# Two transformer-style blocks with gated mixing, attention, recurrent state and feed-forward

A Trainium2 kernel in Tile, and a series of changes to it. Each change is traced through the code, then its result is given.

Most weights arrive by DMA through `Stream`, which splits each `"w"` item into an F32R high part on the scalar engine and a low part on the vector engine, so that `gemm` sums high and low products on the tensor engine into PSUM banks. Most large SBUF tiles come from `Slots`, a list of 41 tags handed out by `take` and returned by `give`; PSUM banks are handed out the same way. The code order is fixed by Python: `at` queues a closure for a later tick and `tick`, called inside the projection loops, runs what is due, so attention, gate and norm work is woven between projections. Dependencies between engines follow from the order in which tiles are written and read. `block1` mixes and feeds forward, `between_blocks` normalises, `block2` runs attention and a chunked recurrent state, and `ffn2` finishes.

## The inputs

The reference program's inputs, by name, type and shape:

~~~text
x: float32 [1, 512, 1024]
norm_mix_g: float32 [1, 1024]
w_in: float32 [1, 1024, 7168]
b_gate: float32 [1, 2048]
norm_v_g: float32 [1, 1024]
w_s: float32 [1, 8, 128, 128]
b_s: float32 [1, 8, 128]
conv_w: float32 [1, 3, 1024]
w_proj_a: float32 [1, 1024, 1024]
w_proj_b: float32 [1, 1024, 1024]
w_out: float32 [1, 1024, 1024]
norm_ff_g: float32 [1, 1024]
w_ff1: float32 [1, 1024, 4096]
w_ff2: float32 [1, 4096, 1024]
norm_final_g: float32 [1024]
c_2: float32 [1, 1024]
w_ada_2: float32 [1, 1024, 6144]
b_ada_2: float32 [1, 6144]
g_norm1_2: float32 [1, 1024]
w_in_2: float32 [1, 1024, 3088]
w_fg2_2: float32 [1, 16, 256]
b_fg2_2: float32 [1, 256]
g_gla_out_2: float32 [1, 512]
w_out_2: float32 [1, 1024, 1024]
g_norm2_2: float32 [1, 1024]
w_up_2: float32 [1, 1024, 5632]
w_conv_2: float32 [1, 3, 5632]
b_conv_2: float32 [1, 5632]
w_down_2: float32 [1, 2816, 1024]
g_final_2: float32 [1024]
~~~

## The kernel

This version passes the check below. Parts that the changes do not touch are left out, as marked.

~~~python
from contextlib import ExitStack
import numpy as np
import concourse.bass as bass
import concourse.tile as tile
from concourse import masks, mybir
from concourse._compat import with_exitstack
F32 = mybir.dt.float32
F32R = mybir.dt.float32r
BF16 = mybir.dt.bfloat16
AF = mybir.ActivationFunctionType
ALU = mybir.AluOpType
T = 512
HT = 256
KT = 8
EPS = 1e-6
NEG = -1e30
SLOTS = 41
NH = 6
HALVES = (slice(0, HT), slice(HT, T))
VECS = [
    ("norm_mix_g", 8), ("b_gate", 16), ("norm_v_g", 8), ("conv_w", 24), ("norm_ff_g", 8),
    ("norm_final_g", 8), ("b_ada_2", 48), ("g_norm1_2", 8), ("b_fg2_2", 2),
    ("g_gla_out_2", 4), ("g_norm2_2", 8), ("w_conv_2", 132), ("b_conv_2", 44), ("g_final_2", 8),
]
VOFF = {}
# ... lines 26 to 29 left out
NV = _o
class Slots:
    def __init__(self, pool, prefix, n):
        self.pool = pool
        self.avail = [f"{prefix}{i}" for i in range(n)]
        self.tag = {}
    def take(self, shape, dt, name):
        tag = self.avail.pop(0)
        t = self.pool.tile(list(shape), dt, tag=tag, name=name)
        self.tag[id(t)] = (tag, t)
        return t
    def give(self, *tiles):
        for t in tiles:
            self.avail.append(self.tag.pop(id(t))[0])
class Stream:
    def __init__(self, k, items, ahead_dma=4, ahead_split=4, reserve=5):
        self.k = k
        self.items = items
# ... lines 48 to 56 left out
    def _dma(self):
        kind, ap, info = self.items[self.n_dma]
        t = self.k.slots.take([128, ap.shape[-1]], F32, "raw")
        self.k.nc.sync.dma_start(out=t, in_=ap)
        self.raw[self.n_dma] = t
        self.n_dma += 1
    def _high(self):
        while True:
            i = self.n_split
            kind, ap, info = self.items[i]
            while self.n_dma <= i:
                self._dma()
            raw = self.raw.pop(i)
            k = self.k
            self.n_split += 1
# ... lines 72 to 75 left out
        n = ap.shape[-1]
        hi = k.slots.take([128, n], F32R, "hi")
        lo = k.slots.take([128, n], F32R, "lo")
        k.nc.scalar.activation(out=hi, in_=raw, func=AF.Copy)
        self.half.append((i, raw, hi, lo))
    def _low(self):
        i, raw, hi, lo = self.half.pop(0)
        self.k.nc.vector.tensor_tensor(out=lo, in0=raw, in1=hi.bitcast(F32), op=ALU.subtract)
        self.parts[i] = (hi, lo)
        self.k.slots.give(raw)
    def load_ahead(self, n=None):
        while (
            self.n_dma < min(self.n_split + (n or self.ahead_dma), len(self.items))
            and len(self.k.slots.avail) > self.reserve
        ):
            self._dma()
    def work_ahead(self):
        while len(self.parts) < self.ahead_split:
            if self.n_split < len(self.items) and len(self.k.slots.avail) >= self.reserve + 2:
                self._high()
                self.load_ahead()
                if len(self.half) > 1:
                    self._low()
            else:
                if self.half and self.n_split == len(self.items):
                    self._low()
                break
    def split_one(self):
        self._high()
        self._low()
    def next(self):
        i = self.pos
        while self.items[i][0] != "w":
            i += 1
        while i not in self.parts:
            if not self.half:
                self._high()
            self._low()
        self.pos = i + 1
        w = self.parts.pop(i)
        self.load_ahead()
        self.work_ahead()
        return w
    def done(self, w):
        self.k.slots.give(*w)
        self.load_ahead()
class Kern:
    def __init__(self, ctx, tc, d, out):
# ... lines 124 to 127 left out
        P = lambda name, bufs, **kw: ctx.enter_context(tc.tile_pool(name=name, bufs=bufs, **kw))
# ... lines 129 to 136 left out
    def at(self, delay, fn, late=0):
        self.seq += 1
        self.due.append((self.now + delay, late, self.seq, fn))
    def tick(self):
        self.now += 1
        while True:
            ready = [e for e in self.due if e[0] <= self.now]
            if not ready:
                return
            e = min(ready, key=lambda e: e[:3])
            self.due.remove(e)
            e[3]()
    def drain(self):
        while self.due:
            self.tick()
    def tmp(self, n=T):
        t = self.tp.tile([128, T], F32, tag="tmp", name="tmp")
        return t if n == T else t[:, 0:n]
    def bank(self):
        return self.banks.take([128, T], F32, "mm")
    def pf(self, *ps):
        self.banks.give(*ps)
    def pair(self, dt=F32R, name="act"):
        return self.slots.take([128, 2, T], dt, name)
    def v(self, name, k):
        o = VOFF[name] + k
        return self.vec[:, o:o + 1]
    def split_act(self, src, dst, t=slice(0, T)):
        nc = self.nc
        nc.scalar.activation(out=dst[:, 0, t], in_=src, func=AF.Copy)
        nc.vector.tensor_tensor(
            out=dst[:, 1, t], in0=src, in1=dst[:, 0, t].bitcast(F32), op=ALU.subtract
        )
    def gemm(self, acts, ps, w, t=slice(0, T), ks=None, first=True, last=True):
        nc = self.nc
        hi, lo = w
        ks = list(range(len(acts))) if ks is None else ks
        full = t.stop - t.start == T
        for n, k in enumerate(ks):
# ... lines 176 to 182 left out
            if full and n == 3 and len(ks) > 4:
                self.tick()
    def proj(self, acts):
        w = self.stream.next()
        ps = self.bank()
        self.gemm(acts, ps, w)
        self.stream.done(w)
        return ps
    def proj_halves(self, acts, n, consume, whole=False):
        W, PS = [], []
        for hf in range(2):
            for i in range(n):
                if hf == 0:
                    W.append(self.stream.next())
                if whole:
                    if hf == 0:
                        PS.append(self.bank())
                    ps = PS[i]
                else:
                    ps = self.bank()
                self.gemm(acts, ps[:, HALVES[hf]], W[i], t=HALVES[hf])
                if hf == 1:
                    self.stream.done(W[i])
                if not whole:
                    consume(i, hf, ps)
                elif hf == 1:
                    consume(i, ps)
                self.tick()
    def proj_n(self, acts, ncol, consume):
        nc = self.nc
        for c in range(ncol):
            W = []
            for hf in range(2):
                banks = [self.bank() for _ in range(2)]
                for kp in range(4):
                    if hf == 0:
                        W.append(self.stream.next())
                    hi, lo = W[kp]
                    for kk in range(2):
                        k = kp * 2 + kk
                        a = acts[k]
                        cs = slice(kk * 512, (kk + 1) * 512)
                        for j in range(2):
                            t = slice(hf * HT + j * 128, hf * HT + (j + 1) * 128)
                            b = banks[j]
                            nc.tensor.matmul(out=b, lhsT=a[:, 0, t], rhs=hi[:, cs], start=(k == 0), stop=False)
                            nc.tensor.matmul(out=b, lhsT=a[:, 0, t], rhs=lo[:, cs], start=False, stop=False)
                            nc.tensor.matmul(out=b, lhsT=a[:, 1, t], rhs=hi[:, cs], start=False, stop=(k == KT - 1))
                    if hf == 1:
                        self.stream.done(W[kp])
                    if kp < 3:
                        self.tick()
                consume(c, hf, banks)
                self.tick()
    def acc_new(self, n):
        both = self.slots.take([128, 2, T], F32, "acc")
        self.acc_tile = both
        self.accs = [both[:, i, :] for i in range(n)]
    def sq_acc(self, src, first, t=slice(0, T), gain=None, last=False):
        nc = self.nc
        for acc, g in zip(self.accs, [1.0, gain]):
            if first:
                nc.scalar.activation(out=acc[:, t], in_=src, func=AF.Square, scale=g)
            else:
                s = self.tmp(t.stop - t.start)
                nc.scalar.activation(out=s, in_=src, func=AF.Square, scale=g)
                eng = nc.vector if last else nc.gpsimd
                eng.tensor_tensor(out=acc[:, t], in0=acc[:, t], in1=s, op=ALU.add)
# ... lines 251 to 261 left out
    def small(self, n, name):
        return self.sp.tile([128, n], F32, tag=name, name=name)
    def power(self, src, n, width):
# ... lines 265 to 269 left out
        return r
    def bcast(self, cols):
        nc = self.nc
        ps = self.bank()
        for j, c in enumerate(cols):
            nc.tensor.matmul(
                out=ps[:, j * 128:(j + 1) * 128], lhsT=c.to_broadcast([128, 128]),
                rhs=self.ident, start=True, stop=True,
            )
        return ps
    def rstd_cols(self, hf):
        sums = self.token_sums(self.accs[:1], (2 * hf, 2 * hf + 1))
        r = self.power(sums[:, 0:2], 2, 1024)
        self.pf(sums)
        return [r[:, 0:1], r[:, 1:2]]
    def scaled(self, H, hf, cols, gain, bias):
        nc = self.nc
        rb = self.bcast(cols)
        t = HALVES[hf]
        low = []
        for k in range(KT):
            s = self.tmp(HT)
            nc.vector.scalar_tensor_tensor(
                out=s, in0=self.X[:, k, t], scalar=gain(k), in1=rb[:, 0:HT], op0=ALU.mult, op1=ALU.mult
            )
            if len(H) <= k:
                H.append(self.pair())
            h = H[k]
            b = bias(k)
            nc.scalar.activation(out=h[:, 0, t], in_=s, func=AF.Identity, bias=b)
            low.append((h, s, b))
            if k >= 2:
                self.low_part(t, *low.pop(0))
        for e in low:
            self.low_part(t, *e)
        self.pf(rb)
    def low_part(self, t, h, s, b):
        self.nc.vector.scalar_tensor_tensor(
            out=h[:, 1, t], in0=s, scalar=b, in1=h[:, 0, t].bitcast(F32), op0=ALU.add, op1=ALU.subtract
        )
    def ada_piece(self, raw, n):
        nc = self.nc
        junk = self.tp.tile([128, 1024], F32, tag="junk", name="junk", bufs=1)
# ... lines 313 to 334 left out
    def m(self, j, k):
        return self.mod[:, j * 8 + k:j * 8 + k + 1]
    def setup(self):
        nc, d, c = self.nc, self.d, self.const
        self.vec = c.tile([128, NV], F32, name="vec")
        self.X = c.tile([128, KT, T], F32, name="x")
# ... lines 341 to 348 left out
        self.ones = c.tile([128, 1], F32, name="ones")
        nc.gpsimd.memset(self.ones, 1.0)
        self.mhalf = c.tile([128, 1], F32, name="mhalf")
        nc.gpsimd.memset(self.mhalf, -0.5)
        self.ident = c.tile([128, 128], F32, name="ident")
        masks.make_identity(nc, self.ident)
        self.identb = c.tile([128, 128], BF16, name="identb")
# ... lines 356 to 361 left out
        self.maskb = c.tile([128, 128], BF16, name="maskb")
        nc.gpsimd.tensor_copy(out=self.maskb, in_=mk)
        self.fg2 = c.tile([128, 256], F32R, name="fg2")
        self.mod = c.tile([128, 48], F32, name="mod")
    def late_setup(self):
        nc, d = self.nc, self.d
        self.wst = self.slots.take([128, 8, 128], F32, "wst")
        nc.gpsimd.dma_start(out=self.wst, in_=d["wst"])
        self.bsb = self.slots.take([128, 8, 128], F32, "bsb")
        nc.gpsimd.dma_start(
            out=self.bsb,
            in_=d["bs"].rearrange("g i -> (g i)").partition_broadcast(128).rearrange("p (g i) -> p g i", i=128),
        )
        self.csilu = self.slots.take([128, 1024], F32, "csilu")
        nc.gpsimd.dma_start(out=self.csilu, in_=d["c"].rearrange("o n -> (o n)").partition_broadcast(128))
        raw = self.tmp(256)
        nc.gpsimd.dma_start(out=raw, in_=d["fg2"])
        nc.gpsimd.tensor_copy(out=self.fg2, in_=raw)
        low = self.fg2[64:128, :]
        nc.gpsimd.tensor_tensor(out=low, in0=raw[64:128, :], in1=low.bitcast(F32), op=ALU.subtract)
        nc.gpsimd.memset(self.wst[64:128, :, 0:64], 0.0)
    def block1(self):
        nc = self.nc
        X = self.X
        XG = [self.pair() for _ in range(KT)]
        g = lambda k: self.v("norm_mix_g", k)
        def gained(hf, ks=range(KT)):
            t = HALVES[hf]
            for k in ks:
                x = X[:, k, t]
                nc.scalar.activation(out=XG[k][:, 0, t], in_=x, func=AF.Copy, scale=g(k))
                nc.vector.scalar_tensor_tensor(
                    out=XG[k][:, 1, t], in0=x, scalar=g(k), in1=XG[k][:, 0, t].bitcast(F32),
                    op0=ALU.mult, op1=ALU.subtract,
                )
        R = []
        def sums(hf):
            t = HALVES[hf]
            for k in range(KT):
                self.sq_acc(X[:, k, t], k == 0, t, last=True)
            self.at(3, lambda: R.extend(self.rstd_cols(hf)))
        H = []
        def whole():
            rb = self.bcast(R)
            for k in range(KT):
                self.at(k // 2, lambda k=k: h_tile(k, rb))
        def h_tile(k, rb):
            s = self.tmp()
            nc.vector.scalar_tensor_tensor(
                out=s, in0=X[:, k, :], scalar=g(k), in1=rb, op0=ALU.mult, op1=ALU.mult
            )
            h = self.pair()
            self.split_act(s, h)
            H.append(h)
            if k == KT - 1:
                self.pf(rb)
                self.slots.give(self.acc_tile)
        self.acc_new(1)
        gained(0, range(4))
        self.stream.split_one()
        gained(0, range(4, 8))
        self.stream.ahead_split = 1
        self.at(2, lambda: gained(1, range(4)))
        self.at(3, lambda: gained(1, range(4, 8)))
        self.at(3, lambda: sums(0))
        self.at(3, lambda: setattr(self.stream, "ahead_split", 4))
        self.at(5, lambda: sums(1))
        self.at(10, whole)
        self.at(14, self.late_setup)
        V = {}
        vts = [self.slots.take([128, 2, T], F32, "vg") for _ in range(4)]
        ss = self.small(8, "ss")
        def v_out(c, hf, banks):
            if c == 0:
                self.at(4, lambda: v_gelu(c, hf, banks))
            else:
                v_gelu(c, hf, banks)
        def v_gelu(c, hf, banks):
            for j in range(2):
                n = hf * 2 + j
                t = vts[n][:, c, :]
                nc.scalar.activation(out=t, in_=banks[j], func=AF.Gelu, scale=R[n])
                junk = self.tmp()
                nc.scalar.activation(out=junk, in_=t, func=AF.Square, accum_out=ss[:, c * 4 + n:c * 4 + n + 1])
                V[n, c] = t
            self.pf(*banks)
        self.proj_n(XG, 2, v_out)
        self.slots.give(*XG)
        U = {}
        def emit_u(g):
            ps = self.proj(H)
            t = self.tmp()
            nc.scalar.activation(out=t, in_=ps, func=AF.Gelu)
            self.pf(ps)
            U[g] = t
        def vnorm():
            s4 = self.small(4, "s4")
            nc.vector.tensor_tensor(out=s4, in0=ss[:, 0:4], in1=ss[:, 4:8], op=ALU.add)
            rs = self.power(s4, 4, 1024)
            for c in range(2):
                for j in range(4):
                    nc.vector.tensor_scalar_mul(V[j, c], V[j, c], rs[:, j:j + 1])
        A = []
        def emit_gate(g):
            ps = self.bank()
            c, o = divmod(g, 4)
            for n in range(4):
                nc.tensor.matmul(
                    out=ps[:, n * 128:(n + 1) * 128], lhsT=V[n, c][:, o * 128:(o + 1) * 128],
                    rhs=self.wst[:, g, :], start=True, stop=True,
                )
            t = self.tmp()
            nc.vector.scalar_tensor_tensor(
                out=t.rearrange("p (n i) -> p n i", i=128), in0=ps.rearrange("p (n i) -> p n i", i=128),
                scalar=self.v("norm_v_g", g),
                in1=self.bsb[:, g, :].unsqueeze(1).to_broadcast([128, 4, 128]), op0=ALU.mult, op1=ALU.add,
            )
            self.pf(ps)
            nc.vector.tensor_tensor(out=t, in0=t, in1=U.pop(g), op=ALU.mult)
            a = self.pair()
            self.split_act(t, a)
            A.append(a)
        emit_u(0)
        vnorm()
        self.tick()
        emit_u(1)
        self.tick()
        for g in range(8):
            emit_gate(g)
            if g + 2 < 8:
                emit_u(g + 2)
                self.tick()
        self.slots.give(self.wst, self.bsb, *vts)
        nc.scalar.activation(out=self.csilu, in_=self.csilu, func=AF.Silu)
        def gated(inp, bias):
            ps = self.proj(H)
            s = self.tmp()
            nc.scalar.activation(out=s, in_=ps, func=AF.Sigmoid, bias=bias)
            self.pf(ps)
            self.tick()
            return s, self.proj(inp)
        D, dts = [], []
        for i in range(8):
            s, ps = gated(A, self.v("b_gate", i))
            if i % 2 == 0:
                dts.append(self.pair(F32, "da"))
            t = dts[-1][:, i % 2, :]
            nc.vector.tensor_tensor(out=t, in0=s, in1=ps, op=ALU.mult)
# ... lines 510 to 514 left out
        for i in range(8):
            ps = self.proj(H)
            cg = self.tmp()
            nc.scalar.activation(out=cg, in_=ps, func=AF.Copy)
            self.pf(ps)
            self.tick()
# ... lines 521 to 540 left out
        M = []
# ... lines 542 to 553 left out
        XG = []
# ... lines 555 to 580 left out
            def put():
                rb = self.bcast([ms[:, j:j + 1] for j in range(4)])
                nc.vector.tensor_copy(out=r2, in_=rb)
                self.pf(rb)
            self.at(2, put)
        self.at(2, ff_scale)
        for grp in range(4):
            Z = []
            for f in range(8):
                ps = self.proj(XG)
                t = self.tmp()
                nc.scalar.activation(out=t, in_=ps, func=AF.Relu)
                nc.vector.tensor_tensor(out=t, in0=t, in1=ps, op=ALU.mult)
                self.pf(ps)
                z = self.pair()
                self.split_act(t, z)
                Z.append(z)
                self.tick()
            def add(i, ps, t=slice(0, T)):
                s = self.tmp(t.stop - t.start)
                nc.vector.tensor_tensor(out=s, in0=ps[:, t], in1=r2[:, t], op=ALU.mult)
                self.pf(ps)
                x = X[:, i, t]
                nc.vector.tensor_tensor(out=x, in0=x, in1=s, op=ALU.add)
            if grp < 3:
                for i in range(8):
                    add(i, self.proj(Z))
                    self.tick()
                self.slots.give(*Z)
        self.slots.give(*XG)
        self.acc_new(2)
        for i in range(8 - NH):
            add(i, self.proj(Z))
            self.sq_acc(X[:, i, :], i == 0, gain=self.v("norm_final_g", i))
            self.tick()
        H2 = []
        def add_half(n, hf, ps):
            i = 8 - NH + n
            t = HALVES[hf]
            add(i, ps, t)
            self.sq_acc(X[:, i, t], False, t, self.v("norm_final_g", i), last=n >= NH - 2)
            if n == NH - 1:
                self.at(2, lambda: self.between_blocks(H2, hf))
        self.proj_halves(Z, NH, add_half)
        self.slots.give(*Z, r2)
        return H2
    def between_blocks(self, H, hf):
        nc = self.nc
        sums = self.token_sums(self.accs, (2 * hf, 2 * hf + 1))
        ms = self.small(4, "ms8")
        nc.vector.tensor_scalar(
            out=ms[:, 0:2], in0=sums[:, 0:2], scalar1=1.0 / 1024, scalar2=EPS, op0=ALU.mult, op1=ALU.add
        )
        nc.vector.tensor_scalar_mul(ms[:, 2:4], sums[:, 2:4], 1.0 / 1024)
        self.pf(sums)
        nc.vector.scalar_tensor_tensor(
            out=ms[:, 2:4], in0=ms[:, 0:2], scalar=EPS, in1=ms[:, 2:4], op0=ALU.mult, op1=ALU.add
        )
        r = self.small(4, "r4")
        mh = self.mhalf.to_broadcast([128, 2])
        nc.gpsimd.tensor_tensor(out=r[:, 2:4], in0=ms[:, 2:4], in1=mh, op=ALU.pow)
        nc.gpsimd.tensor_tensor(out=r[:, 0:2], in0=ms[:, 0:2], in1=mh, op=ALU.pow)
        def put():
            self.scaled(H, hf, [r[:, 2:3], r[:, 3:4]], lambda k: self.m(1, k), lambda k: self.m(0, k))
            self.at(12, lambda: own(0, []))
        def own(k0, rb):
            if k0 == 0:
                rb.append(self.bcast([r[:, 0:1], r[:, 1:2]]))
            for k in range(k0, k0 + 2):
                x = self.X[:, k, HALVES[hf]]
                nc.vector.scalar_tensor_tensor(
                    out=x, in0=x, scalar=self.v("norm_final_g", k), in1=rb[0][:, 0:HT], op0=ALU.mult, op1=ALU.mult
                )
            if k0 + 2 < KT:
                self.at(1, lambda: own(k0 + 2, rb))
            else:
                self.pf(*rb)
        self.at(1, put)
        if hf == 1:
            self.slots.give(self.acc_tile)
    def att_start(self):
        self.att = [(p, qb) for p in range(4) for qb in range(4)]
        self.at(1, self.att_next)
    def att_next(self):
        if not self.att:
            return
        if self.att[0][0] not in self.QK:
            self.at(1, self.att_next)
            return
        p, qb = self.att.pop(0)
        nc = self.nc
        q, k, kl = self.QK[p]
        nk = (qb + 1) * 128
        nw = max(nk, 256)
        Z = [self.bank() for _ in range(2)]
        for h in range(2):
            s = slice(h * 64, h * 64 + 64)
            t = slice(qb * 128, nk)
            nc.tensor.matmul(out=Z[h][:, 0:nw], lhsT=q[:, h, t], rhs=k[:, h, 0:nw], start=True, stop=False)
            nc.tensor.matmul(out=Z[h][:, 0:nw], lhsT=q[s, h, t], rhs=kl[s, 0:nw], start=False, stop=False)
            nc.tensor.matmul(
                out=Z[h][:, nk - 128:nk], lhsT=self.identb, rhs=self.maskb, start=False, stop=True
            )
        if qb == 3:
            self.slots.give(q, k)
            if p % 2:
                self.slots.give(self.KL.pop(0))
        at = self.pair(F32, "att")
        a = [at[:, h, 0:nk] for h in range(2)]
        z = [Z[h][:, 0:nk] for h in range(2)]
        for h in range(2):
            nc.scalar.activation(out=a[h], in_=z[h], func=AF.Abs)
        for h in range(2):
            nc.scalar.activation(out=a[h], in_=a[h], func=AF.Exp, scale=-1.0)
        for h in range(2):
            nc.scalar.activation(out=a[h], in_=a[h], func=AF.Ln, bias=1.0)
        def logs():
            ct = self.pair(F32, "cum")
            c = ct[:, :, 0:nk]
            for h in range(2):
                nc.vector.scalar_tensor_tensor(out=a[h], in0=z[h], scalar=0.0, in1=a[h], op0=ALU.max, op1=ALU.add)
            for h in range(2):
                nc.vector.tensor_tensor_scan(
                    out=c[:, h, ::-1], data0=self.ones.to_broadcast([128, nk]), data1=a[h][:, ::-1],
                    initial=0.0, op0=ALU.mult, op1=ALU.add,
                )
            for h in range(2):
                nc.vector.tensor_tensor(out=c[:, h, :], in0=z[h], in1=c[:, h, :], op=ALU.subtract)
                self.pf(Z[h])
            self.slots.give(at)
            self.at(1, lambda: weights(ct, c))
        def weights(ct, c):
            nc.scalar.activation(out=c, in_=c, func=AF.Exp)
            self.at(0, self.att_next)
            self.at(1, lambda: turn(ct, c), 1)
        def turn(ct, c):
            W = []
            for h in range(2):
# ... lines 719 to 722 left out
                if h == 0:
                    nc.vector.tensor_copy(out=w[:, 0:nk], in_=tr[:, 0:nk])
                else:
                    nc.scalar.activation(out=w[:, 0:nk], in_=tr[:, 0:nk], func=AF.Copy)
                self.pf(tr)
                W.append(w)
            self.slots.give(ct)
            self.at(2, lambda: pv(W))
        def pv(W):
            if qb == 0:
                self.pv = self.bank()
            for h in range(2):
                for b in range(qb + 1):
                    nc.tensor.matmul(
                        out=self.pv[h * 64:h * 64 + 64, qb * 128:(qb + 1) * 128],
                        lhsT=self.SV[b][:, p * 128 + h * 64:p * 128 + h * 64 + 64],
                        rhs=W[h][:, b * 128:(b + 1) * 128], start=(b == 0), stop=(b == qb),
                    )
            if qb == 3:
                m = self.pair()
                self.split_act(self.pv, m)
                self.pf(self.pv)
                self.MIX[p] = m
        self.at(1, logs)
    def gate_factor(self, acts):
        nc = self.nc
        w = self.stream.next()
        hi, lo = w
        turns = lambda t: t.rearrange("p (k g two c) -> p (k g) two c", two=2, c=16, g=4)[:, :, 1, :]
        nc.vector.tensor_copy(out=turns(hi), in_=turns(lo).bitcast(F32))
        ps = self.bank()
        for k in range(KT):
            for j in range(2):
                nc.tensor.matmul(
                    out=ps, lhsT=hi[:, k * 128:(k + 1) * 128], rhs=acts[k][:, j, :],
                    start=(k + j == 0), stop=(k + j == KT),
                )
        self.stream.done(w)
        gf = self.pair(F32R, "gf")
        nc.scalar.activation(out=gf[:, 0, :], in_=ps, func=AF.Copy)
        for g in (1, 3):
            r = slice(g * 32, g * 32 + 32)
            a = gf[r, 0, :]
            nc.vector.tensor_tensor(out=a, in0=ps[r, :], in1=a.bitcast(F32), op=ALU.subtract)
        self.pf(ps)
        return gf
    def block2(self, H):
        nc = self.nc
        X = self.X
        self.QK, self.MIX = {}, {}
        svt = [self.pair(F32, "sv") for _ in range(2)]
        self.SV = [svt[j // 2][:, j % 2, :] for j in range(4)]
        def put(dst):
            def f(c, hf, banks):
                for j in range(2):
                    (nc.scalar.copy if j else nc.vector.tensor_copy)(out=dst[hf * 2 + j], in_=banks[j])
                self.pf(*banks)
            return f
        self.proj_n(H, 1, put(self.SV))
        nc.scalar.preload_act_table_set("natural_log_exp_and_others")
        self.KL = []
        up, dn = slice(0, 64), slice(64, 128)
        def emit_qk(p):
            q = self.pair(F32R, "q")
            k = self.pair(F32R, "k")
            if p % 2 == 0:
                self.KL.append(self.pair(F32R, "kl"))
            kl = self.KL[-1][:, p % 2, :]
            ps = self.proj(H)
            for h, (a, b) in enumerate(((up, dn), (dn, up))):
                nc.scalar.activation(out=q[a, h, :], in_=ps[a, :], func=AF.Copy, scale=0.125)
                nc.vector.scalar_tensor_tensor(
                    out=q[b, h, :], in0=ps[a, :], scalar=0.125, in1=q[a, h, :].bitcast(F32),
                    op0=ALU.mult, op1=ALU.subtract,
                )
            self.pf(ps)
            self.tick()
            ps = self.proj(H)
            nc.scalar.activation(out=k[:, 0, :], in_=ps, func=AF.Copy)
            nc.vector.tensor_tensor(out=kl, in0=ps, in1=k[:, 0, :].bitcast(F32), op=ALU.subtract)
            self.pf(ps)
            nc.gpsimd.tensor_copy(out=k[dn, 1, :], in_=k[dn, 0, :].bitcast(F32))
            nc.gpsimd.tensor_copy(out=k[up, 1, :], in_=k[dn, 0, :].bitcast(F32))
            nc.gpsimd.tensor_copy(out=k[dn, 0, :], in_=k[up, 0, :].bitcast(F32))
            self.QK[p] = q, k, kl
            self.tick()
        emit_qk(0)
        self.att_start()
        gf = self.gate_factor(H)
        reset = self.slots.take([128, T], F32, "reset")
        nc.gpsimd.memset(reset, 1.0)
        nc.gpsimd.memset(reset.rearrange("p (c t) -> p c t", t=64)[:, :, 0:1], 0.0)
        cum = self.pair(F32, "gcum")
        dec = self.sp.tile([128, 2, 8], F32, tag="dec", name="dec")
        def gate1(i):
            ps = self.bank()
            nc.tensor.matmul(out=ps, lhsT=self.fg2[:, i * 128:(i + 1) * 128], rhs=gf[:, 0, :], start=True, stop=True)
            b = self.v("b_fg2_2", i)
            y = self.tmp()
            a = cum[:, i, :]
            nc.vector.tensor_scalar(out=y, in0=ps, scalar1=b, scalar2=0.0, op0=ALU.add, op1=ALU.min)
            nc.scalar.activation(out=a, in_=ps, func=AF.Abs, bias=b)
            self.pf(ps)
            nc.scalar.activation(out=a, in_=a, func=AF.Exp, scale=-1.0)
            nc.scalar.activation(out=a, in_=a, func=AF.Ln, bias=1.0)
            self.at(1, lambda: gate2(i, y))
        def gate2(i, y):
            cu = cum[:, i, :]
            nc.vector.tensor_tensor(out=y, in0=y, in1=cu, op=ALU.subtract)
            nc.vector.tensor_tensor_scan(
                out=cu, data0=reset, data1=y, initial=0.0, op0=ALU.mult, op1=ALU.add
            )
            c3 = cu.rearrange("p (c t) -> p c t", t=64)
            nc.scalar.activation(out=dec[:, i, :].unsqueeze(2), in_=c3[:, :, 63:64], func=AF.Exp, scale=1.0 / 16)
            y3 = y.rearrange("p (c t) -> p c t", t=64)
            nc.vector.tensor_tensor(
                out=y3, in0=c3[:, :, 63:64].to_broadcast([128, 8, 64]), in1=c3, op=ALU.subtract
            )
            nc.scalar.activation(out=cu, in_=y, func=AF.Exp, scale=1.0 / 16)
            if i == 1:
                self.slots.give(reset, gf)
        self.at(2, lambda: gate1(0))
        self.at(5, lambda: gate1(1))
        self.tick()
        emit_qk(1)
        emit_qk(2)
        kn = self.pair(F32, "kn")
        def turn_k(i):
            tr = self.bank()
            for b in range(4):
                nc.tensor.transpose(tr[:, b * 128:(b + 1) * 128], cum[:, i, b * 128:(b + 1) * 128], self.ident)
            nc.scalar.copy(out=kn[:, i, :], in_=tr)
            self.pf(tr)
            if i == 1:
                self.slots.give(cum)
        for i in range(2):
            ps = self.proj(H)
            kd = cum[:, i, :]
            nc.vector.tensor_tensor(out=kd, in0=kd, in1=ps, op=ALU.mult)
            self.pf(ps)
            self.at(2, lambda i=i: turn_k(i))
            self.tick()
        emit_qk(3)
        gvt = [self.pair(F32, "gv") for _ in range(2)]
        GV = [gvt[j // 2][:, j % 2, :] for j in range(4)]
        self.proj_n(H, 1, put(GV))
        S = [self.slots.take([128, 8, 128], F32, "state") for _ in range(2)]
        def states(i, par, banks):
            b_ = self.bank()
            banks.append(b_)
            s = slice(par * 64, par * 64 + 64)
            for b in range(4):
                for h in range(2):
                    nc.tensor.matmul(
                        out=b_[h * 64:h * 64 + 64, b * 128:(b + 1) * 128],
                        lhsT=kn[s, i, b * 128 + h * 64:b * 128 + h * 64 + 64],
                        rhs=GV[b][s, (i * 2 + h) * 128:(i * 2 + h + 1) * 128], start=True, stop=True,
                    )
            if par == 0:
                self.at(1, lambda: states(i, 1, banks))
                return
            for c in range(8):
                src = banks[c % 2][:, (c // 2) * 128:(c // 2 + 1) * 128]
                if c == 0:
                    nc.vector.tensor_copy(out=S[i][:, c, :], in_=src)
                else:
                    nc.vector.scalar_tensor_tensor(
                        out=S[i][:, c, :], in0=S[i][:, c - 1, :], scalar=dec[:, i, c:c + 1], in1=src,
                        op0=ALU.mult, op1=ALU.add,
                    )
            self.pf(*banks)
            if i == 1:
                self.slots.give(kn, *gvt)
# ... lines 896 to 901 left out
        O = []
        SQ = []
        def outs(hd):
            i, h = divmod(hd, 2)
            if h == 0:
                O.append(self.pair(F32, "o"))
                SQ.append(self.pair(F32, "sq"))
            ps = self.bank()
            for n in range(4):
                c = h * 4 + n
                nc.tensor.matmul(
                    out=ps[:, n * 128:(n + 1) * 128], lhsT=S[i][:, c, :], rhs=gq[i][:, c, :, :],
                    start=True, stop=True,
                )
            src = ps.rearrange("p (n h t) -> p h n t", n=4, h=2)
            t = slice(h * HT, h * HT + HT)
            nc.vector.tensor_copy(out=O[i][:, :, t].rearrange("p h (n t) -> p h n t", t=64), in_=src)
            nc.scalar.activation(
                out=SQ[i][:, :, t].rearrange("p h (n t) -> p h n t", t=64), in_=src, func=AF.Square
            )
            self.pf(ps)
            if hd == 3:
                self.slots.give(*gq, *S)
                self.at(2, norm1)
        R = []
# ... lines 927 to 933 left out
        def norm2(i):
            rb = self.bcast([R[0][:, 4 * i + j:4 * i + j + 1] for j in range(4)])
            o = O[i // 2][:, i % 2, :]
            nc.vector.scalar_tensor_tensor(
                out=o, in0=o, scalar=self.v("g_gla_out_2", i), in1=rb, op0=ALU.mult, op1=ALU.mult
            )
            self.pf(rb)
            self.normed += 1
        self.normed = 0
        for i in range(2):
            ps = self.proj(H)
            for h in range(2):
                s = slice(h * 64, h * 64 + 64)
                nc.vector.tensor_scalar_mul(
                    gq[i][s, :, h, :], ps[s, :].rearrange("p (c t) -> p c t", t=64), 0.125
                )
            self.pf(ps)
            if i == 1:
                for hd in range(4):
                    self.at(2 + hd, lambda hd=hd: outs(hd))
            self.tick()
        GG = []
        for i in range(4):
            ps = self.proj(H)
            if i % 2 == 0:
                g2 = self.pair(F32, "gg")
                GG.append(g2)
            nc.vector.tensor_copy(out=g2[:, i % 2, :], in_=ps)
# ... lines 962 to 964 left out
        W, PS = [], []
        order = [k for k in (0, 1, 2, 3)]
        for i in range(8 - NH):
            W.append(self.stream.next())
            PS.append(self.bank())
            if i == 0:
                while self.att or 3 not in self.MIX or self.normed < 4:
                    self.tick()
                mix = [self.MIX[p] for p in range(4)]
            self.gemm(mix, PS[i], W[i], ks=order, last=False)
            if i == 0:
                for h in range(2):
                    nc.scalar.activation(out=GG[h], in_=GG[h], func=AF.Silu)
                    nc.vector.tensor_tensor(out=GG[h], in0=GG[h], in1=O[h], op=ALU.mult)
                    for j in range(2):
# ... lines 980 to 985 left out
        self.acc_new(1)
        def add(i, ps, t=slice(0, T), last=False):
            x = X[:, i, t]
            nc.vector.scalar_tensor_tensor(
                out=x, in0=ps[:, t], scalar=self.m(2, i), in1=x, op0=ALU.mult, op1=ALU.add
            )
            self.pf(ps)
            self.sq_acc(x, i == 0, t, last=last)
# ... lines 994 to 998 left out
        H2 = []
        def add_half(n, hf, ps):
            add(8 - NH + n, ps, HALVES[hf], n >= NH - 2)
            if n == NH - 1:
                self.at(2, lambda: self.norm2(H2, hf))
# ... lines 1004 to 1006 left out
    def norm2(self, H, hf):
        cols = self.rstd_cols(hf)
        if hf == 1:
            self.slots.give(self.acc_tile)
        self.at(1, lambda: self.scaled(H, hf, cols, lambda k: self.m(4, k), lambda k: self.m(3, k)))
# ... lines 1012 to 1025 left out
    def ffn2(self, H):
        nc = self.nc
        X = self.X
        gates = {}
        Z = []
        def up(f, part, ps):
            y = self.conv(ps, f + 22 * (1 - part))
            if part == 0:
# ... lines 1034 to 1039 left out
            Z.append(z)
        def add(i, ps, t=slice(0, T)):
            x = X[:, i, t]
            nc.vector.scalar_tensor_tensor(
                out=x, in0=ps[:, t], scalar=self.m(5, i), in1=x, op0=ALU.mult, op1=ALU.add
            )
            self.pf(ps)
        self.proj_halves(H, 4, lambda i, ps: up(i // 2, i % 2, ps), whole=True)
        for grp in range(3):
# ... lines 1049 to 1054 left out
            if grp < 2:
# ... lines 1056 to 1059 left out
                Z = []
        self.slots.give(*H)
        self.acc_new(1)
        W, PS = [], []
# ... lines 1064 to 1068 left out
        for i in range(8 - NH):
# ... lines 1070 to 1073 left out
            self.tick()
        def add_half(n, hf, ps):
            i = 8 - NH + n
            t = HALVES[hf]
            add(i, ps, t)
            self.sq_acc(X[:, i, t], False, t, last=n >= NH - 2)
            if n == NH - 1:
                self.at(2 - 2 * hf, lambda: self.finish(hf))
# ... lines 1082 to 1086 left out
        def put():
            rb = self.bcast(cols)
            for g in range(4):
                s = self.tmp()
                for j in range(2):
                    k = 2 * g + j
                    nc.vector.scalar_tensor_tensor(
                        out=s[:, j * HT:(j + 1) * HT], in0=self.X[:, k, HALVES[hf]], scalar=self.v("g_final_2", k),
                        in1=rb[:, 0:HT], op0=ALU.mult, op1=ALU.mult,
                    )
                nc.sync.dma_start(out=self.out[hf, g], in_=s)
            self.pf(rb)
        self.at(1, put)
@with_exitstack
def body(ctx: ExitStack, tc: tile.TileContext, d, out):
# ... lines 1102 to 1121 left out
    for g in range(4):
        for i in range(8):
            add(d["w_ff1"][g * 8 + i])
        for i in range(8):
            add(d["w_ff2"][g * 8 + i])
    first = items
    items = []
    n = 0
    for i, it in enumerate(first):
        items.append(it)
        if i >= 22 and i % 2 == 0 and n < 48:
            items.append(("a", d["w_ada"][n], n))
            n += 1
    for i in range(4):
        add(d["w_sv"][i])
    for i in (0, 4, 16, 1, 5, 2, 6, 10, 11, 3, 7):
        add(win2[i])
    for i in range(4):
        add(d["w_gv"][i])
    for i in (8, 9, 12, 13, 14, 15):
        add(win2[i])
    for i in range(8):
        add(d["w_out_2"][i])
    for g in range(3):
        for f in range(g * 8, min(g * 8 + 8, 22)):
            add(d["w_up"][22 + f])
            add(d["w_up"][f])
        for i in range(8):
            add(d["w_down"][g * 8 + i] if g < 2 else d["w_down3"][i])
    with tc.manual_schedule():
        k.stream = Stream(k, items)
        k.setup()
        H = k.block1()
        H = k.block2(H)
        k.ffn2(H)
def _a(w):
    kk, c = w.shape
    return np.ascontiguousarray(w.reshape(kk // 128, 128, c // 128, 128).transpose(2, 1, 0, 3)).reshape(c // 128, 128, kk)
def _b(w):
    c = w.shape[1]
    return np.ascontiguousarray(w.reshape(4, 2, 128, c // 512, 512).transpose(3, 0, 2, 1, 4)).reshape(c // 512 * 4, 128, 1024)
def _cols(v):
    return np.asarray(v).reshape(-1, 128)
def _arrays(inputs):
# ... lines 1166 to 1168 left out
    gf = np.tile(w_in2[:, 3072:3088], (1, 8))
    arrays = {
# ... lines 1171 to 1174 left out
        "fg2": np.tile(x["w_fg2_2"][0], (8, 1)),
# ... lines 1176 to 1194 left out
OUT_SHAPE = (2, 4, 128, 512)
def kernel(**inputs):
# ... lines 1197 to 1200 left out
    d = {
        n: nc.dram_tensor(f"in_{n}_dram", a.shape, mybir.dt.from_np(a.dtype), kind="ExternalInput").ap()
        for n, a in arrays.items()
    }
    out = nc.dram_tensor("out_0_dram", OUT_SHAPE, F32, kind="ExternalOutput").ap()
# ... lines 1206 to 1211 left out
~~~

## The check

Each version is built for the chip and then run in the instruction-level simulator with its race detector on. The run must end, and the outputs must be finite and agree with the reference within bounds. A version can fail by a data race (a PSUM bank conflict among them), a semaphore race, a deadlock, NaN or inf, wrong values, a read of memory that it has not written, or a refusal by the build. The simulator fills memory that was never written with NaN and refuses most reads of bytes that still belong to an earlier tile. Tile gives a tile its slot at its first write; tiles of one tag take their slots in the order in which the code first writes them, while other ready work may be reordered; a deadlock over slots is found when the kernel is built.

## Change 1, to the kernel above

~~~diff
--- before.py
+++ after.py
@@ -404,7 +404,7 @@
         def whole():
             rb = self.bcast(R)
             for k in range(KT):
-                self.at(k // 2, lambda k=k: h_tile(k, rb))
+                self.at(k // 2 * 2, lambda k=k: h_tile(k, rb))
         def h_tile(k, rb):
             s = self.tmp()
             nc.vector.scalar_tensor_tensor(
@@ -417,17 +417,14 @@
                 self.pf(rb)
                 self.slots.give(self.acc_tile)
         self.acc_new(1)
-        gained(0, range(4))
-        self.stream.split_one()
-        gained(0, range(4, 8))
+        gained(0)
         self.stream.ahead_split = 1
-        self.at(2, lambda: gained(1, range(4)))
-        self.at(3, lambda: gained(1, range(4, 8)))
+        self.at(1, lambda: gained(1))
         self.at(3, lambda: sums(0))
         self.at(3, lambda: setattr(self.stream, "ahead_split", 4))
         self.at(5, lambda: sums(1))
-        self.at(10, whole)
-        self.at(14, self.late_setup)
+        self.at(9, whole)
+        self.at(8, self.late_setup)
         V = {}
         vts = [self.slots.take([128, 2, T], F32, "vg") for _ in range(4)]
         ss = self.small(8, "ss")
@@ -447,6 +444,7 @@
             self.pf(*banks)
         self.proj_n(XG, 2, v_out)
         self.slots.give(*XG)
+        nc.scalar.activation(out=self.csilu, in_=self.csilu, func=AF.Silu)
         U = {}
         def emit_u(g):
             ps = self.proj(H)
@@ -481,8 +479,8 @@
             a = self.pair()
             self.split_act(t, a)
             A.append(a)
+        vnorm()
         emit_u(0)
-        vnorm()
         self.tick()
         emit_u(1)
         self.tick()
@@ -801,9 +799,9 @@
             nc.scalar.activation(out=k[:, 0, :], in_=ps, func=AF.Copy)
             nc.vector.tensor_tensor(out=kl, in0=ps, in1=k[:, 0, :].bitcast(F32), op=ALU.subtract)
             self.pf(ps)
-            nc.gpsimd.tensor_copy(out=k[dn, 1, :], in_=k[dn, 0, :].bitcast(F32))
-            nc.gpsimd.tensor_copy(out=k[up, 1, :], in_=k[dn, 0, :].bitcast(F32))
-            nc.gpsimd.tensor_copy(out=k[dn, 0, :], in_=k[up, 0, :].bitcast(F32))
+            nc.vector.tensor_copy(out=k[dn, 1, :], in_=k[dn, 0, :].bitcast(F32))
+            nc.vector.tensor_copy(out=k[up, 1, :], in_=k[dn, 0, :].bitcast(F32))
+            nc.vector.tensor_copy(out=k[dn, 0, :], in_=k[up, 0, :].bitcast(F32))
             self.QK[p] = q, k, kl
             self.tick()
         emit_qk(0)
@@ -842,10 +840,9 @@
             if i == 1:
                 self.slots.give(reset, gf)
         self.at(2, lambda: gate1(0))
-        self.at(5, lambda: gate1(1))
+        self.at(4, lambda: gate1(1))
         self.tick()
         emit_qk(1)
-        emit_qk(2)
         kn = self.pair(F32, "kn")
         def turn_k(i):
             tr = self.bank()
@@ -862,10 +859,10 @@
             self.pf(ps)
             self.at(2, lambda i=i: turn_k(i))
             self.tick()
-        emit_qk(3)
         gvt = [self.pair(F32, "gv") for _ in range(2)]
         GV = [gvt[j // 2][:, j % 2, :] for j in range(4)]
         self.proj_n(H, 1, put(GV))
+        emit_qk(2)
         S = [self.slots.take([128, 8, 128], F32, "state") for _ in range(2)]
         def states(i, par, banks):
             b_ = self.bank()
@@ -952,6 +949,7 @@
                 for hd in range(4):
                     self.at(2 + hd, lambda hd=hd: outs(hd))
             self.tick()
+        emit_qk(3)
         GG = []
         for i in range(4):
             ps = self.proj(H)
@@ -1134,11 +1132,11 @@
             n += 1
     for i in range(4):
         add(d["w_sv"][i])
-    for i in (0, 4, 16, 1, 5, 2, 6, 10, 11, 3, 7):
+    for i in (0, 4, 16, 1, 5, 10, 11):
         add(win2[i])
     for i in range(4):
         add(d["w_gv"][i])
-    for i in (8, 9, 12, 13, 14, 15):
+    for i in (2, 6, 8, 9, 3, 7, 12, 13, 14, 15):
         add(win2[i])
     for i in range(8):
         add(d["w_out_2"][i])
~~~

This change regroups the start of `block1` (`gained`, `late_setup`, `whole`, `vnorm`, the `csilu` Silu), moves three `k` copies to the vector engine, and reorders `emit_qk` calls with the `win2` items. Two things are to be checked: whether `slots.avail` covers every take while `late_setup`, `h_tile` and `proj_n` overlap, and whether `gate2` has written `cum[:, i, :]` before the `kd` product reads it.

`late_setup` runs at tick 8. `XG` 8, `acc` 1, `vts` 4 and its own 3 make 16, and the stream holds four parts, one half-split item and four raw tiles, 8 + 3 + 4 = 15, so 10 of 41 slots are free. One refill and the `h_tile` takes at ticks 9 to 15, against what `done` returns, bring this to 4. Every take is served.

In `block2`, counting ticks after `gate_factor`, `gate2` falls on 3 and 5. The lone tick and the four of `emit_qk(1)` end at 5, and the first `kd` product follows tick 6. That holds too.

`late_setup` loads `c` into `csilu` once. The added line after `self.slots.give(*XG)` turns it into Silu(c). The line after `self.slots.give(self.wst, self.bsb, *vts)` still stands and takes Silu of that. By then the stream has handed out 16 items and split at most 21, while the first `"a"` item has index 23. All 48 `w_ada` items therefore meet Silu(Silu(c)): 0.49 instead of 0.73 at c = 1. The modulation of block 2 is wrong.

Verdict: it gives wrong values.

Result: the version gave wrong values.

~~~text
output 0 (1, 512, 1024): relative error 2.564e-01 (under 2e-2 is asked for); farthest at (0, 332, 24): 2.478989839553833 for -3.3555214405059814
~~~

## Change 2, to the kernel above

~~~diff
--- before.py
+++ after.py
@@ -492,7 +492,6 @@
                 emit_u(g + 2)
                 self.tick()
         self.slots.give(self.wst, self.bsb, *vts)
-        nc.scalar.activation(out=self.csilu, in_=self.csilu, func=AF.Silu)
         def gated(inp, bias):
             ps = self.proj(H)
             s = self.tmp()
@@ -609,19 +608,19 @@
                 self.slots.give(*Z)
         self.slots.give(*XG)
         self.acc_new(2)
-        for i in range(8 - NH):
+        for i in range(3):
             add(i, self.proj(Z))
             self.sq_acc(X[:, i, :], i == 0, gain=self.v("norm_final_g", i))
             self.tick()
         H2 = []
         def add_half(n, hf, ps):
-            i = 8 - NH + n
+            i = 3 + n
             t = HALVES[hf]
             add(i, ps, t)
-            self.sq_acc(X[:, i, t], False, t, self.v("norm_final_g", i), last=n >= NH - 2)
-            if n == NH - 1:
+            self.sq_acc(X[:, i, t], False, t, self.v("norm_final_g", i), last=n > 2)
+            if n == 4:
                 self.at(2, lambda: self.between_blocks(H2, hf))
-        self.proj_halves(Z, NH, add_half)
+        self.proj_halves(Z, 5, add_half)
         self.slots.give(*Z, r2)
         return H2
     def between_blocks(self, H, hf):
@@ -633,28 +632,25 @@
         )
         nc.vector.tensor_scalar_mul(ms[:, 2:4], sums[:, 2:4], 1.0 / 1024)
         self.pf(sums)
-        nc.vector.scalar_tensor_tensor(
-            out=ms[:, 2:4], in0=ms[:, 0:2], scalar=EPS, in1=ms[:, 2:4], op0=ALU.mult, op1=ALU.add
-        )
-        r = self.small(4, "r4")
+        r = self.small(6, "r6")
         mh = self.mhalf.to_broadcast([128, 2])
+        nc.gpsimd.tensor_tensor(out=r[:, 0:2], in0=ms[:, 0:2], in1=mh, op=ALU.pow)
+        nc.vector.reciprocal(out=ms[:, 0:2], in_=ms[:, 0:2])
+        nc.vector.tensor_tensor(out=ms[:, 2:4], in0=ms[:, 2:4], in1=ms[:, 0:2], op=ALU.mult)
+        nc.vector.tensor_scalar_add(ms[:, 2:4], ms[:, 2:4], EPS)
         nc.gpsimd.tensor_tensor(out=r[:, 2:4], in0=ms[:, 2:4], in1=mh, op=ALU.pow)
-        nc.gpsimd.tensor_tensor(out=r[:, 0:2], in0=ms[:, 0:2], in1=mh, op=ALU.pow)
+        nc.vector.tensor_tensor(out=r[:, 4:6], in0=r[:, 0:2], in1=r[:, 2:4], op=ALU.mult)
         def put():
-            self.scaled(H, hf, [r[:, 2:3], r[:, 3:4]], lambda k: self.m(1, k), lambda k: self.m(0, k))
-            self.at(12, lambda: own(0, []))
-        def own(k0, rb):
-            if k0 == 0:
-                rb.append(self.bcast([r[:, 0:1], r[:, 1:2]]))
-            for k in range(k0, k0 + 2):
+            self.scaled(H, hf, [r[:, 4:5], r[:, 5:6]], lambda k: self.m(1, k), lambda k: self.m(0, k))
+            self.at(12, own)
+        def own():
+            rb = self.bcast([r[:, 0:1], r[:, 1:2]])
+            for k in range(KT):
                 x = self.X[:, k, HALVES[hf]]
                 nc.vector.scalar_tensor_tensor(
-                    out=x, in0=x, scalar=self.v("norm_final_g", k), in1=rb[0][:, 0:HT], op0=ALU.mult, op1=ALU.mult
+                    out=x, in0=x, scalar=self.v("norm_final_g", k), in1=rb[:, 0:HT], op0=ALU.mult, op1=ALU.mult
                 )
-            if k0 + 2 < KT:
-                self.at(1, lambda: own(k0 + 2, rb))
-            else:
-                self.pf(*rb)
+            self.pf(rb)
         self.at(1, put)
         if hf == 1:
             self.slots.give(self.acc_tile)
@@ -801,9 +797,9 @@
             nc.scalar.activation(out=k[:, 0, :], in_=ps, func=AF.Copy)
             nc.vector.tensor_tensor(out=kl, in0=ps, in1=k[:, 0, :].bitcast(F32), op=ALU.subtract)
             self.pf(ps)
-            nc.gpsimd.tensor_copy(out=k[dn, 1, :], in_=k[dn, 0, :].bitcast(F32))
-            nc.gpsimd.tensor_copy(out=k[up, 1, :], in_=k[dn, 0, :].bitcast(F32))
-            nc.gpsimd.tensor_copy(out=k[dn, 0, :], in_=k[up, 0, :].bitcast(F32))
+            nc.vector.tensor_copy(out=k[dn, 1, :], in_=k[dn, 0, :].bitcast(F32))
+            nc.vector.tensor_copy(out=k[up, 1, :], in_=k[dn, 0, :].bitcast(F32))
+            nc.vector.tensor_copy(out=k[dn, 0, :], in_=k[up, 0, :].bitcast(F32))
             self.QK[p] = q, k, kl
             self.tick()
         emit_qk(0)
@@ -842,10 +838,9 @@
             if i == 1:
                 self.slots.give(reset, gf)
         self.at(2, lambda: gate1(0))
-        self.at(5, lambda: gate1(1))
+        self.at(4, lambda: gate1(1))
         self.tick()
         emit_qk(1)
-        emit_qk(2)
         kn = self.pair(F32, "kn")
         def turn_k(i):
             tr = self.bank()
@@ -862,10 +857,10 @@
             self.pf(ps)
             self.at(2, lambda i=i: turn_k(i))
             self.tick()
-        emit_qk(3)
         gvt = [self.pair(F32, "gv") for _ in range(2)]
         GV = [gvt[j // 2][:, j % 2, :] for j in range(4)]
         self.proj_n(H, 1, put(GV))
+        emit_qk(2)
         S = [self.slots.take([128, 8, 128], F32, "state") for _ in range(2)]
         def states(i, par, banks):
             b_ = self.bank()
@@ -952,6 +947,7 @@
                 for hd in range(4):
                     self.at(2 + hd, lambda hd=hd: outs(hd))
             self.tick()
+        emit_qk(3)
         GG = []
         for i in range(4):
             ps = self.proj(H)
@@ -1134,11 +1130,11 @@
             n += 1
     for i in range(4):
         add(d["w_sv"][i])
-    for i in (0, 4, 16, 1, 5, 2, 6, 10, 11, 3, 7):
+    for i in (0, 4, 16, 1, 5, 10, 11):
         add(win2[i])
     for i in range(4):
         add(d["w_gv"][i])
-    for i in (8, 9, 12, 13, 14, 15):
+    for i in (2, 6, 8, 9, 3, 7, 12, 13, 14, 15):
         add(win2[i])
     for i in range(8):
         add(d["w_out_2"][i])
~~~

This change drops the Silu line in `block1`, rewrites the statistics in `between_blocks`, runs five columns by halves, and reorders `emit_qk` calls with the `win2` items. Two things are to be checked: whether `r[:, 4:6]` equals the combined factor of both norms although `ms` is updated in place, and whether `csilu` holds the Silu of `c` when `ada_piece` reads it.

Call `ms[:, 0:2]` a, the mean square plus `EPS`, and `ms[:, 2:4]` b, the mean square with the gain. GPSIMD writes a^-1/2 to `r[:, 0:2]` before `reciprocal` overwrites a; that write-after-read on one tile is tracked, so the vector engine waits. Then b becomes b/a + `EPS`, its power -1/2 goes to `r[:, 2:4]`, and the product in `r[:, 4:6]` is (b + a·`EPS`)^-1/2, the combined factor. The columns are 3 + 5 = 8, with `n == 4` the last. This place holds.

`late_setup` fills `csilu` by DMA with `c`. The removed line, after `self.slots.give(self.wst, self.bsb, *vts)`, was the step that turned this tile into Silu(c). It stood after 16 requests to the stream, with at most 21 items split, and the first `"a"` item has index 23, so all 48 `w_ada` items came after it.

Now the same reader finds `c` itself: 1 in place of 0.73, and -1 in place of -0.27. The columns of `mod` that `scaled` takes through `self.m` are built from the wrong vector, and block 2 is scaled and shifted wrongly.

Verdict: it gives wrong values.

Result: the version gave wrong values.

~~~text
output 0 (1, 512, 1024): relative error 8.203e-01 (under 2e-2 is asked for); farthest at (0, 351, 486): 21.55040740966797 for 5.753143787384033
~~~

## Change 3, to the kernel above

~~~diff
--- before.py
+++ after.py
@@ -801,9 +801,9 @@
             nc.scalar.activation(out=k[:, 0, :], in_=ps, func=AF.Copy)
             nc.vector.tensor_tensor(out=kl, in0=ps, in1=k[:, 0, :].bitcast(F32), op=ALU.subtract)
             self.pf(ps)
-            nc.gpsimd.tensor_copy(out=k[dn, 1, :], in_=k[dn, 0, :].bitcast(F32))
-            nc.gpsimd.tensor_copy(out=k[up, 1, :], in_=k[dn, 0, :].bitcast(F32))
-            nc.gpsimd.tensor_copy(out=k[dn, 0, :], in_=k[up, 0, :].bitcast(F32))
+            nc.vector.tensor_copy(out=k[dn, 1, :], in_=k[dn, 0, :].bitcast(F32))
+            nc.vector.tensor_copy(out=k[up, 1, :], in_=k[dn, 0, :].bitcast(F32))
+            nc.vector.tensor_copy(out=k[dn, 0, :], in_=k[up, 0, :].bitcast(F32))
             self.QK[p] = q, k, kl
             self.tick()
         emit_qk(0)
@@ -842,10 +842,9 @@
             if i == 1:
                 self.slots.give(reset, gf)
         self.at(2, lambda: gate1(0))
-        self.at(5, lambda: gate1(1))
+        self.at(4, lambda: gate1(1))
         self.tick()
         emit_qk(1)
-        emit_qk(2)
         kn = self.pair(F32, "kn")
         def turn_k(i):
             tr = self.bank()
@@ -862,10 +861,10 @@
             self.pf(ps)
             self.at(2, lambda i=i: turn_k(i))
             self.tick()
-        emit_qk(3)
         gvt = [self.pair(F32, "gv") for _ in range(2)]
         GV = [gvt[j // 2][:, j % 2, :] for j in range(4)]
         self.proj_n(H, 1, put(GV))
+        emit_qk(2)
         S = [self.slots.take([128, 8, 128], F32, "state") for _ in range(2)]
         def states(i, par, banks):
             b_ = self.bank()
@@ -952,6 +951,7 @@
                 for hd in range(4):
                     self.at(2 + hd, lambda hd=hd: outs(hd))
             self.tick()
+        emit_qk(3)
         GG = []
         for i in range(4):
             ps = self.proj(H)
@@ -1134,11 +1134,11 @@
             n += 1
     for i in range(4):
         add(d["w_sv"][i])
-    for i in (0, 4, 16, 1, 5, 2, 6, 10, 11, 3, 7):
+    for i in (0, 4, 16, 1, 5, 10, 11):
         add(win2[i])
     for i in range(4):
         add(d["w_gv"][i])
-    for i in (8, 9, 12, 13, 14, 15):
+    for i in (2, 6, 8, 9, 3, 7, 12, 13, 14, 15):
         add(win2[i])
     for i in range(8):
         add(d["w_out_2"][i])
~~~

This change moves three `k` copies from GPSIMD to the vector engine, starts `gate1(1)` one tick sooner, and places `emit_qk(2)` and `emit_qk(3)` later, with `win2` items reordered. Two things are to be checked: whether `gate2` has written `cum[:, i, :]` before the `kd` product reads it, and whether the `items` order and `slots.avail` serve every `emit_qk` at its new place.

Count ticks after `gate_factor`. The lone `self.tick()` is 1. Each `proj(H)` ticks once inside `gemm`, and `emit_qk` ticks after each of its two projections, so `emit_qk(1)` covers 2 to 5. `gate1` runs at 2 and 4, `gate2` at 3 and 5. The `kd` products follow ticks 6 and 8, so both writes of `cum` stand before their reads.

Requests run 0, 4; 16; 1, 5; 10, 11; four `w_gv`; 2, 6; 8, 9; 3, 7; 12 to 15, which is the new `items` order.

`att_next` gives back the first `q`, `k` at tick 7 and the second with their `kl` at 15; `cum` goes at 10. At `emit_qk(2)`, after tick 17, `H` 8, `svt` 2, one `MIX`, `kn`, `gvt` 2 and one `ct` make 15. The stream holds at most 8 + 3 + 4 = 15, so at least 11 of 41 are free for 3 takes. At `emit_qk(3)` at most 21 are held (`S`, `gq`, two `MIX`, `q`, `k`, `kl` and two score pairs included). In that case the two `next` calls before it found 3 and 4 slots free, below the 7 that `work_ahead` asks for, so the stream is down to 4 + 3 + 4 = 11 and 9 are free. `emit_qk(3)` takes 2, sharing `kl`, and tick 26 takes at most 3 more, for `ct`, `O` and `SQ`. From tick 27 the third `q`, `k`, then `gq` and `S`, come back.

Verdict: it passes the check.

Result: the version passed the check.

## Change 4, to the kernel above

~~~diff
--- before.py
+++ after.py
@@ -81,6 +81,9 @@
     def _low(self):
         i, raw, hi, lo = self.half.pop(0)
         self.k.nc.vector.tensor_tensor(out=lo, in0=raw, in1=hi.bitcast(F32), op=ALU.subtract)
+        if self.items[i][2] == "turns":
+            turns = lambda t: t.rearrange("p (k two c) -> p k two c", two=2, c=16)[:, :, 1, :]
+            self.k.nc.vector.tensor_copy(out=turns(hi), in_=turns(lo).bitcast(F32))
         self.parts[i] = (hi, lo)
         self.k.slots.give(raw)
     def load_ahead(self, n=None):
@@ -669,22 +672,19 @@
             return
         p, qb = self.att.pop(0)
         nc = self.nc
-        q, k, kl = self.QK[p]
+        qk = self.QK[p]
         nk = (qb + 1) * 128
-        nw = max(nk, 256)
         Z = [self.bank() for _ in range(2)]
         for h in range(2):
             s = slice(h * 64, h * 64 + 64)
-            t = slice(qb * 128, nk)
-            nc.tensor.matmul(out=Z[h][:, 0:nw], lhsT=q[:, h, t], rhs=k[:, h, 0:nw], start=True, stop=False)
-            nc.tensor.matmul(out=Z[h][:, 0:nw], lhsT=q[s, h, t], rhs=kl[s, 0:nw], start=False, stop=False)
+            nc.tensor.matmul(
+                out=Z[h][:, 0:nk], lhsT=qk[s, 0, qb * 128:nk], rhs=qk[s, 1, 0:nk], start=True, stop=False
+            )
             nc.tensor.matmul(
                 out=Z[h][:, nk - 128:nk], lhsT=self.identb, rhs=self.maskb, start=False, stop=True
             )
         if qb == 3:
-            self.slots.give(q, k)
-            if p % 2:
-                self.slots.give(self.KL.pop(0))
+            self.slots.give(qk)
         at = self.pair(F32, "att")
         a = [at[:, h, 0:nk] for h in range(2)]
         z = [Z[h][:, 0:nk] for h in range(2)]
@@ -747,9 +747,7 @@
     def gate_factor(self, acts):
         nc = self.nc
         w = self.stream.next()
-        hi, lo = w
-        turns = lambda t: t.rearrange("p (k g two c) -> p (k g) two c", two=2, c=16, g=4)[:, :, 1, :]
-        nc.vector.tensor_copy(out=turns(hi), in_=turns(lo).bitcast(F32))
+        hi = w[0]
         ps = self.bank()
         for k in range(KT):
             for j in range(2):
@@ -780,32 +778,17 @@
             return f
         self.proj_n(H, 1, put(self.SV))
         nc.scalar.preload_act_table_set("natural_log_exp_and_others")
-        self.KL = []
-        up, dn = slice(0, 64), slice(64, 128)
         def emit_qk(p):
-            q = self.pair(F32R, "q")
-            k = self.pair(F32R, "k")
-            if p % 2 == 0:
-                self.KL.append(self.pair(F32R, "kl"))
-            kl = self.KL[-1][:, p % 2, :]
-            ps = self.proj(H)
-            for h, (a, b) in enumerate(((up, dn), (dn, up))):
-                nc.scalar.activation(out=q[a, h, :], in_=ps[a, :], func=AF.Copy, scale=0.125)
-                nc.vector.scalar_tensor_tensor(
-                    out=q[b, h, :], in0=ps[a, :], scalar=0.125, in1=q[a, h, :].bitcast(F32),
-                    op0=ALU.mult, op1=ALU.subtract,
-                )
-            self.pf(ps)
-            self.tick()
-            ps = self.proj(H)
-            nc.scalar.activation(out=k[:, 0, :], in_=ps, func=AF.Copy)
-            nc.vector.tensor_tensor(out=kl, in0=ps, in1=k[:, 0, :].bitcast(F32), op=ALU.subtract)
-            self.pf(ps)
-            nc.gpsimd.tensor_copy(out=k[dn, 1, :], in_=k[dn, 0, :].bitcast(F32))
-            nc.gpsimd.tensor_copy(out=k[up, 1, :], in_=k[dn, 0, :].bitcast(F32))
-            nc.gpsimd.tensor_copy(out=k[dn, 0, :], in_=k[up, 0, :].bitcast(F32))
-            self.QK[p] = q, k, kl
-            self.tick()
+            t = self.pair(F32, "qk")
+            for i in range(2):
+                ps = self.proj(H)
+                if i == 0:
+                    nc.vector.tensor_scalar_mul(t[:, 0, :], ps, 0.125)
+                else:
+                    nc.scalar.copy(out=t[:, 1, :], in_=ps)
+                    self.QK[p] = t
+                self.pf(ps)
+                self.tick()
         emit_qk(0)
         self.att_start()
         gf = self.gate_factor(H)
@@ -833,11 +816,13 @@
                 out=cu, data0=reset, data1=y, initial=0.0, op0=ALU.mult, op1=ALU.add
             )
             c3 = cu.rearrange("p (c t) -> p c t", t=64)
-            nc.scalar.activation(out=dec[:, i, :].unsqueeze(2), in_=c3[:, :, 63:64], func=AF.Exp, scale=1.0 / 16)
             y3 = y.rearrange("p (c t) -> p c t", t=64)
             nc.vector.tensor_tensor(
                 out=y3, in0=c3[:, :, 63:64].to_broadcast([128, 8, 64]), in1=c3, op=ALU.subtract
             )
+            self.at(1, lambda: gate3(i, y, cu, c3))
+        def gate3(i, y, cu, c3):
+            nc.scalar.activation(out=dec[:, i, :].unsqueeze(2), in_=c3[:, :, 63:64], func=AF.Exp, scale=1.0 / 16)
             nc.scalar.activation(out=cu, in_=y, func=AF.Exp, scale=1.0 / 16)
             if i == 1:
                 self.slots.give(reset, gf)
@@ -1135,7 +1120,7 @@
     for i in range(4):
         add(d["w_sv"][i])
     for i in (0, 4, 16, 1, 5, 2, 6, 10, 11, 3, 7):
-        add(win2[i])
+        items.append(("w", win2[i], "turns" if i == 16 else None))
     for i in range(4):
         add(d["w_gv"][i])
     for i in (8, 9, 12, 13, 14, 15):
~~~

This change keeps queries and keys as one F32 `qk` pair with a single score matmul per head, moves the `turns` copy into `_low`, and defers the gate exponentials to `gate3`. Two things are to be checked: whether `Z[h]` receives the full scaled head product plus mask from 64-partition operands, and whether `gate3` has written `cum` and `dec` before `kd` and `states` read them.

`emit_qk` writes `ps` times 0.125 to plane 0 and the key projection to plane 1 of one F32 tile. A projection's 128 partitions are two heads of 64, and `s` selects the same 64 in both operands, so one matmul contracts the whole head; in F32 there is no low part to add. With `start=True` it writes columns 0 to `nk` - 1 of the head's own bank. The Trainium skill's PSUM page says a matmul without the first flag adds where the bit is set, so the mask adds onto the last 128 columns just written.

`turns` now acts in `_low`, after `lo` is written and only for `win2[16]`. Its 32 groups of 32 are the former 8 × 4, with the same second 16.

Count ticks after `gate_factor`: `gate1` 2 and 5, `gate2` 3 and 6, `gate3` 4 and 7. The lone tick, `emit_qk(1)` and `emit_qk(2)` end at 9, and the first `kd` follows tick 10. `gate3` reads column 63 into `dec` before overwriting `cu`, and `states` is defined only after `proj_n` for `GV`.

Verdict: it passes the check.

Result: the version passed the check.

## Change 5, on top of change 4

~~~diff
--- before.py
+++ after.py
@@ -388,9 +388,9 @@
         X = self.X
         XG = [self.pair() for _ in range(KT)]
         g = lambda k: self.v("norm_mix_g", k)
-        def gained(hf, ks=range(KT)):
+        def gained(hf):
             t = HALVES[hf]
-            for k in ks:
+            for k in range(KT):
                 x = X[:, k, t]
                 nc.scalar.activation(out=XG[k][:, 0, t], in_=x, func=AF.Copy, scale=g(k))
                 nc.vector.scalar_tensor_tensor(
@@ -407,7 +407,7 @@
         def whole():
             rb = self.bcast(R)
             for k in range(KT):
-                self.at(k // 2, lambda k=k: h_tile(k, rb))
+                self.at(k // 2 * 2, lambda k=k: h_tile(k, rb))
         def h_tile(k, rb):
             s = self.tmp()
             nc.vector.scalar_tensor_tensor(
@@ -420,17 +420,14 @@
                 self.pf(rb)
                 self.slots.give(self.acc_tile)
         self.acc_new(1)
-        gained(0, range(4))
-        self.stream.split_one()
-        gained(0, range(4, 8))
+        gained(0)
         self.stream.ahead_split = 1
-        self.at(2, lambda: gained(1, range(4)))
-        self.at(3, lambda: gained(1, range(4, 8)))
+        self.at(1, lambda: gained(1))
         self.at(3, lambda: sums(0))
         self.at(3, lambda: setattr(self.stream, "ahead_split", 4))
         self.at(5, lambda: sums(1))
-        self.at(10, whole)
-        self.at(14, self.late_setup)
+        self.at(9, whole)
+        self.at(8, self.late_setup)
         V = {}
         vts = [self.slots.take([128, 2, T], F32, "vg") for _ in range(4)]
         ss = self.small(8, "ss")
~~~

This change makes `gained` cover all eight tiles at once, drops `split_one`, schedules `gained(1)`, `whole` and `late_setup` earlier, and spaces the `h_tile` calls two ticks apart. Two things are to be checked: whether `R` has all four columns when `whole` runs and `H` is complete before `emit_u`, and whether `slots.avail` covers every take while `late_setup`, `h_tile` and `proj_n` overlap.

`proj_n(XG, 2, v_out)` makes 2 × 2 × 4 = 16 ticks. `sums(0)` at 3 queues `rstd_cols` for 6 and `sums(1)` at 5 queues it for 8, so `R` has four columns when `whole` runs at 9. The `h_tile` pairs run at 9, 11, 13 and 15 in sequence order, and `emit_u(0)` comes after tick 16 with `H` at eight. `gained(1)` at tick 1 precedes the first second-half matmul, which follows tick 4. Without `split_one`, `next` itself calls `_high` and `_low` for the first item.

At tick 8 `XG` 8, `acc` 1 and `vts` 4 are held, and the stream has four parts, one half-split item and four raw tiles, 8 + 3 + 4 = 15. `late_setup` takes 3 of the 13 free slots, leaving 10.

The next `next` refills for a net 2, leaving 8. Ticks 9 and 11 take 2 each, leaving 4; `work_ahead` needs 7, so it adds nothing. Each later `done` returns 2 before its tick, so tick 13 goes from 6 to 4 and tick 15 from 8 to 6 before `acc` comes back. No `take` meets an empty list.

Verdict: it passes the check.

Result: the version passed the check.
